# A change to a kernel

A Trainium2 kernel in raw Bass. Each change is traced through the code before it is run; then its result is given, and at the end why.

## The inputs

From the reference program:

~~~python
D_MODEL = 2048
BATCH = 1
SEQ = 256
DEPTH = 2
CHUNK = 64
N_LEFT_CHUNKS = 8
BAND = (N_LEFT_CHUNKS + 1) * CHUNK
A_HEADS = 16
A_HEAD_DIM = 64
A_WIDTH = A_HEADS * A_HEAD_DIM
MAX_REL = 128
N_REL = 2 * MAX_REL + 1
S5_WIDTH = D_MODEL // 2
S5_GROUP = 16
S5_GROUPS = S5_WIDTH // S5_GROUP
S5_STATE = 64
DT_MIN = 0.001
DT_MAX = 0.1
C_HEADS = 16
C_HEAD_DIM = 128
C_WIDTH = C_HEADS * C_HEAD_DIM
Q_BLOCK = 128
EVEN_MIX = A_WIDTH + S5_WIDTH
W_IN_EVEN = 3 * A_WIDTH + S5_WIDTH + A_WIDTH + S5_WIDTH
W_IN_ODD = 3 * C_WIDTH + C_WIDTH + C_HEADS
N_EVEN = (DEPTH + 1) // 2
N_ODD = DEPTH // 2
EPS = 1e-6
N_EVEN_2 = (DEPTH + 1) // 2
N_ODD_2 = DEPTH // 2
NORM_EPS = 1e-6
NEG_INF = -1e30
FORCE_SCORE = 1e30
TINY = 1e-30
D_A = D_MODEL
A_DK = 128
A_HEADS_2 = D_A // 128
A_DV = D_A // A_HEADS_2
A_QK = A_HEADS_2 * A_DK
A_CHUNK = 64
D_B = D_MODEL
B_HEADS = 16
B_DH = D_B // B_HEADS
B_KV = 4
B_HPG = B_HEADS // B_KV
B_KVW = B_KV * B_DH
CMP_LEN = 32
CMP_STRIDE = 16
SEL_LEN = 64
def setup_inputs(seed=0):
    out = dict(first_inputs(seed))
    for name, value in second_inputs(seed + 1).items():
        if name != "x":
            out[name + "_2"] = value
    return out
def setup_inputs(seed=0):
    import zlib
    import numpy as np
    out = dict(_drawn_inputs(seed))
    spreads = {}
    factors = {'norm_even_g': 3.808,
     's5_lambda_re': 64.0,
     's5_lambda_im': 33.88,
     's5_log_dt': 34.128,
     's5_b_re': 47.48,
     's5_b_im': 48.336,
     's5_c_re': 47.368,
     's5_c_im': 48.808,
     'w_glu': 3.265,
     'b_glu': 33.26,
     'norm_odd_g': 8.0}
    for name, (base, spread) in spreads.items():
        noise = np.random.default_rng([zlib.crc32(name.encode()), seed]).standard_normal(out[name].shape)
        drawn = base * np.exp(spread * noise) if base else spread * noise
        out[name] = __import__('jax').numpy.asarray(drawn.astype(out[name].dtype))
    for name, factor in factors.items():
        out[name] = (out[name] * factor).astype(out[name].dtype)
    return out
~~~

## The kernel

This version passes the check below. Parts that the changes do not touch are left out, as marked.

~~~python
from contextlib import ExitStack
import math
import numpy as np
import concourse.bass as bass
from concourse import mybir
F32 = mybir.dt.float32
U32 = mybir.dt.uint32
ALU = mybir.AluOpType
ACT = mybir.ActivationFunctionType
AX_X = mybir.AxisListType.X
P = 128
T = 256
D = 2048
KT = D // P
HALF = P
RING = 7
SLOTS = 12
# ... lines 18 to 21 left out
PAIRS = 8
EVEN = 2 * PAIRS
HEADS = 16
# ... lines 25 to 27 left out
NCMP = 15
N_BLOCKS = GROUPS * NCMP
EARLY_TILES = 7
FIRST_LATE = 18
CMP_LEN, CMP_STRIDE = 32, 16
RGB = 10
CHUNK = 64
LEVELS = 7
TB = 32
# ... lines 37 to 56 left out
def columns(spec):
    out, at = {}, 0
    for name, width in spec:
        out[name] = (at, width)
        at += width
    return out, at
PARAMS, N_PARAMS = columns([
    ("g_even", KT), ("g_odd", KT), ("g_final", KT), ("g_even2", KT), ("g_odd2", KT), ("g_final2", KT),
    ("lam_re", 32), ("lam_im", 32), ("log_dt", 32), ("d_skip", PAIRS), ("b_glu", PAIRS),
    ("b_forget", 1), ("lb", HEADS), ("gain", HEADS), ("pe_k", CMP_LEN), ("pe_v", CMP_LEN),
    ("rg", RGB * 16)])
RG_COLS = dict(w=0, b=4, ba=5, bi=6, lam=7)
CONSTS, N_CONSTS = columns([
    ("half_pi", 1), ("eps", 1), ("ident", P), ("ones", P), ("alibi", 384), ("causal", 384), ("alibi_c", 2 * NCMP),
    ("seen_c", 2 * NCMP), ("slopes", HEADS), ("time", T), ("level", NEAR * TB),
    ("chunk", T), ("pick", HEADS), ("round", 1)])
class Steps:
    def __init__(self, eng, sem):
        self.eng, self.sem = eng, sem
        self.base, self.n, self.i, self.per = 0, 0, 0, 0
    def mark(self, instruction):
        instruction.then_inc(self.sem, 1)
        self.n += 1
        return instruction
# ... lines 81 to 83 left out
        self.base, self.n, self.i, self.per = self.base + self.n, 0, i, per
    def leave(self, times):
        assert self.n == self.per, f"{self.sem}: {self.n} steps per turn, not {self.per}"
        self.base, self.n, self.i, self.per = self.base + times * self.per, 0, 0, 0
# ... lines 88 to 103 left out
def plan(phases):
    units = 0
    landed = [0] * SLOTS
    last = [0] * SLOTS
    for ph in phases:
        ph.base = units
        per = [0] * SLOTS
# ... lines 111 to 114 left out
        for ld in ph.loads:
# ... lines 116 to 118 left out
            ld.free0 = ph.base + prev[ld.slot] if ld.slot in prev else last[ld.slot]
# ... lines 120 to 122 left out
        ph.scratch_free = {s: last[s] for s in ph.scratch}
        for s in range(SLOTS):
            landed[s] += per[s] * ph.turns
            if s in prev:
                last[s] = ph.base + (ph.turns - 1) * ph.units + prev[s]
        units += ph.units * ph.turns
        for s in ph.scratch:
            last[s] = units
    return phases
def program(nc, a, out):
    with ExitStack() as ctx:
        def sb(name, shape, dt=F32):
            return ctx.enter_context(nc.sbuf_tensor(name, shape, dt))
        def signal(name):
            s = ctx.enter_context(nc.semaphore(name))
            signals.append(s)
            return s
        signals = []
        psum = ctx.enter_context(nc.psum_tensor("psum", [P, 8, 512], F32))
        bank = [psum[:, n, :] for n in range(8)]
# ... lines 143 to 151 left out
        def ccol(name, a0=0, width=None):
            c, w = CONSTS[name]
            return con[:, c + a0:c + a0 + (w - a0 if width is None else width)]
        ident, ones = ccol("ident"), ccol("ones")
# ... lines 156 to 164 left out
        skip = sb("skip", [P, T])
# ... lines 166 to 240 left out
        def at(slot, c0, c1):
            if slot == 11:
                return mix_flat[:, 8 * T + c0:8 * T + c1]
            if slot < RING:
                return ring[:, slot, c0:c1]
            if slot == 10:
                return ring[:, 3, HALF_SLOT + c0:HALF_SLOT + c1]
            if slot == 7:
                return ring[:, 6, HALF_SLOT + c0:HALF_SLOT + c1]
            return mix_flat[:, (20, 24)[slot - 8] * T + c0:(20, 24)[slot - 8] * T + c1]
# ... lines 251 to 256 left out
        def lower(slot):
            return at(slot, 0, HALF_SLOT)
        for f in (fast1, fast_odd, fast2, fast_nsa, fast3):
            f.spare, f.spare_slots = [lower(5), at(5, HALF_SLOT, SLOT), lower(6)], (5, 5, 6)
# ... lines 261 to 264 left out
        fast_e.spare, fast_e.spare_slots = [lower(5), at(5, HALF_SLOT, SLOT), wides[1][:, HALF_SLOT:SLOT]], (5, 5)
# ... lines 266 to 268 left out
        def weights(f, q, part, j):
            n0, n1, more = f.pairs[q]
            if j < 8:
                c = ((part % 2) * 8 + j) * P
                return at(f.ph.loads[n1 if part // 2 else n0].slot, c, c + P)
            c = (part * (f.kh - 8) + j - 8) * P
            return at(f.ph.loads[more].slot, c, c + P)
        def pieces(f, q):
            n0, n1, more = f.pairs[q]
            lo, hi = (f.ph.loads[n].slot for n in (n0, n1))
            out = [([lower(lo), at(lo, HALF_SLOT, SLOT), lower(hi), at(hi, HALF_SLOT, SLOT)],
                    [s[:, 0:HALF_SLOT] for s in f.spare])]
            if more is not None:
                e, w = f.ph.loads[more].slot, (f.kh - 8) * P
                out.append(([at(e, n * w, (n + 1) * w) for n in range(4)],
# ... lines 284 to 324 left out
        def tile(ph, n, t):
            return at(ph.loads[n].slot, t * P, (t + 1) * P)
# ... lines 327 to 375 left out
        span_low, decay_low = signal("span_low"), signal("decay_low")
        block_made, value_block_made, first_pair_form, last_form_made = (signal(n) for n in (
            "block_made", "value_block_made", "first_pair_form", "last_form_made"))
        near_made, near_picked, near_summed = (signal(n) for n in ("near_made", "near_picked", "near_summed"))
        blocks_made, att_far, att_ready = (signal(n) for n in ("blocks_made", "att_far", "att_ready"))
# ... lines 381 to 386 stand in the diff
        nkv_ready, near_ready, cur_kv = signal("nkv_ready"), signal("near_ready"), signal("cur_kv")
        xc_ready, rg_gated, rg_e, rg_log, rg_r, rg_a, rg_v, rg_s, rgg_tanh, rgg_used, rg_mixed = (
            signal(n) for n in ("xc_ready", "rg_gated", "rg_e", "rg_log", "rg_r", "rg_a", "rg_v", "rg_s", "rgg_tanh",
                                "rgg_used", "rg_mixed"))
        sp_in, sp_exp = signal("sp_in"), signal("sp_exp")
        s5 = sb("s5", [P, 4, 36])
# ... lines 393 to 401 left out
        cum_row = nc.dram_tensor("cum_row", (HEADS, T), F32, kind="Internal").ap()
# ... lines 403 to 419 left out
        def after(n):
            return n + CREDIT
# ... lines 422 to 430 left out
        def spans(eng, lv):
# ... lines 432 to 435 left out
            yield eng.tensor_tensor(dv[:, :, 0, :], ref, bv[:, :, 0, :], ALU.subtract)
            yield eng.tensor_tensor(dv[:, :, 1, :], bv[:, :, 1, :], ref, ALU.subtract)
        @block.sync
        def _(sp):
            def fill(ph, ld, i, first):
                if ld.src is None:
# ... lines 442 to 446 left out
                    for e in range(2):
                        rows = a["rel"][ds(2 * i + e, 1)].rearrange("a p n -> (a p) n")
                        sp.dma_start(ring[:, ld.slot, 512 + e * T:768 + e * T], rows)\
# ... lines 450 to 459 left out
                sp.dma_start(at(ld.slot, 0, ld.width), ld.src(i)).then_inc(landed[ld.slot], 16)
# ... lines 461 to 487 left out
        def _(pe):
# ... lines 489 to 497 left out
            def values(ph, i, n, dst, units=1):
                wait_load(pe, ph, i, n)
                for tt in range(2):
                    for k in range(KT):
                        mm = pe.matmul(dst[:, tt * P:(tt + 1) * P], h[:, k, tt * P:(tt + 1) * P], tile(ph, n, k),
# ... lines 503 to 532 left out
            def block_products(f, i, q, act, sums, sums_needed, late=None, banks_free=(), hooks=(), begun=0,
# ... lines 534 to 537 left out
                early, later = slice(0, P), slice(P, T)
# ... lines 539 to 611 left out
            def turn_probs(dst, src):
                for c in range(3):
                    mm = pe.transpose(dst[:, c * P:(c + 1) * P], src[:, c * P:(c + 1) * P], ident)
# ... lines 615 to 620 left out
            def drives(i):
# ... lines 622 to 624 left out
                for c in range(2):
                    for t in range(4):
                        rows = slice(32 * t, 32 * t + 32)
                        mm = pe.matmul(bank[DRIVE_BANKS[t]][:, c * T:(c + 1) * T], misc[rows, c * P:(c + 1) * P],
                                       uT[rows, :], start=True, stop=True)
# ... lines 630 to 646 left out
            def scores(i):
                all_reads(fast_e, i, 0)
                pe.wait_ge(bu_used, after(4 * i + 2))
                for c0, width, q0 in ((0, P, 0), (P, T, P)):
                    for e in range(2):
                        qk = slice(64 * e, 64 * e + 64)
# ... lines 653 to 699 left out
            last = PAIRS - 1
            pe.wait_ge(y_mixed, after(last))
# ... lines 702 to 704 left out
            mix_values(last)
            pe.wait_ge(later_read, after(5 * EVEN))
            glu_block(1, 0, 7)
            read_outs(last)
# ... lines 709 to 726 left out
            for k in range(KT):
                t = k % 4
                mm = pe.matmul(bank[6][32 * t:32 * t + 32, 0:T], at(7, 2 * k * HEADS, 2 * (k + 1) * HEADS), raw[:, k, :],
# ... lines 730 to 732 left out
            def two_heads(i, first):
# ... lines 734 to 754 left out
                if first:
                    wait_load(pe, odd1, 0, 1)
                    pe.wait_ge(later_read, after(5 * fast_odd.first))
                    for k in range(KT):
                        mm = pe.matmul(bank[4][:, 0:T], tile(odd1, 1, k), raw[:, k, :], start=k == 0, stop=k == KT - 1)
                        if k == 3:
                            pe.wait_ge(f_kept, after(1))
                            pe.matmul(bank[6][0:HEADS, T:2 * T], ccol("pick"), wide_a[:, 4, :], start=True, stop=True)\
# ... lines 763 to 776 left out
            def near_levels(j):
# ... lines 778 to 780 left out
                for lv in range(NEAR):
                    keys, queries = (kk, qs) if lv == NEAR - 1 else (wide_b[:, lv, :], wide_b[:, lv, :])
                    for b in range(2):
                        for r in range(4):
                            tokens = slice(b * P + r * TB, b * P + (r + 1) * TB)
# ... lines 786 to 789 left out
            def wide_levels(j):
                pe.wait_ge(att_ready, after(j))
                for b in range(2):
                    for r in range(2):
                        keys = slice(b * P + r * TB, b * P + (r + 1) * TB)
                        pe.matmul(bank[6][r * TB:(r + 1) * TB, (2 * b) * TB:(2 * b + 2) * TB], wide_b[:, 6, keys],
                                  wide_b[:, 6, b * P + 2 * TB:(b + 1) * P], start=True, stop=True)
                    for r in (0, 2):
                        keys = slice(b * P + r * TB, b * P + (r + 1) * TB)
# ... lines 799 to 805 left out
            def attend(j):
                v_pair = fast_h.number(j, 1)
                pe.wait_ge(att_ready, after(j + 1))
                pe.wait_ge(first_read, after(2 * v_pair + 2))
                pe.wait_ge(later_read, after(5 * v_pair + 5))
                vN = value_gate[:, 0, :]
                pe.matmul(bank[5][:, 0:P], small[:, 0:P], vN[:, 0:P], start=True, stop=True)
                pe.matmul(bank[5][:, P:T], small[:, P:T], vN[:, P:T], start=True, stop=False)
                pe.matmul(bank[5][:, P:T], far_part, vN[:, 0:P], start=False, stop=True).then_inc(ho_ready, 1)
            def turn_output(j, more=True):
                pe.wait_ge(att_ready, after(j + 2 if more else j + 1))
                pe.wait_ge(ho_norm, after(j + 1))
                for tt in range(2):
                    mm = pe.transpose(bank[4][:, tt * P:(tt + 1) * P], w6[:, 0, 0, tt * P:(tt + 1) * P], ident)
                mm.then_inc(ht_ready, 1)
            def levels(j):
                near_levels(j)
                wide_levels(j)
                far_keys(j)
            def output_and_attend(j, second):
                if not second:
                    turn_output(j - 1)
                attend(j)
            def head(i, first, second=False):
# ... lines 830 to 843 left out
                else:
                    j = i - 1
                    block_products(fast_h, i, 0, of_h, sums_h, 48, None, (),
                                   ((3, lambda: pe.wait_ge(block_made, after(i))), (7 if second else 5, lambda: levels(j))),
# ... lines 848 to 850 left out
                                    (3, lambda: pe.wait_ge(value_block_made, after(i)))),
                                   0, True, (last_form_made, after(i)))
            head(0, True)
            head(1, False, True)
            with pe.Fori(2, HEADS) as i:
# ... lines 856 to 873 stand in the diff
                pe.matmul(bank[0][:, 0:P], weights(fast_nsa, 0, 0, j), of_h(0, j, slice(0, P)), start=j == 0, stop=False)
            pe.wait_ge(cblk_ready, after(2))
            pe.wait_ge(values_windowed, after(1))
            for l in range(CMP_LEN):
                for n in range(2):
# ... lines 879 to 888 left out
            def turn_hidden():
                for n in range(2):
                    rows = slice(64 * n, 64 * n + N_BLOCKS)
                    pe.wait_ge(c_hidden, after(n + 1))
                    pe.transpose(bank[(7, 5)[n]][:, 0:N_BLOCKS], w3[rows, 0, 0:P], ident[rows, rows])\
                        .then_inc(c_turned, 1)
            def compress_out():
# ... lines 896 to 898 left out
                pe.matmul(bank[4][:, 0:GROUPS * NCMP], at(9, 0, P), w2[:, 0, 0:GROUPS * NCMP], start=True, stop=True)\
                    .then_inc(c_out, 1)
                pe.wait_ge(c_silu, after(2))
                for g in range(GROUPS):
                    mm = pe.matmul(bank[5][0:NCMP, g * P:(g + 1) * P], w2[:, 1, g * NCMP:(g + 1) * NCMP],
                                   at(9, P, 2 * P), start=True, stop=True)
# ... lines 905 to 921 left out
            def turn(i, e):
# ... lines 923 to 925 left out
                for tt in range(2):
                    mm = pe.transpose(bank[5 + tt][0:NCMP, 384:512], prob_c[:, tt, :], ident)
# ... lines 928 to 958 left out
            def rg_block(i, first):
                def gates():
# ... lines 961 to 963 left out
                    for g in range(2):
                        for e in range(2):
                            for c in range(2):
                                mm = pe.matmul(bank[6 + g][:, e * T:(e + 1) * T], at(7, (4 * g + 2 * e + c) * P,
# ... lines 968 to 993 left out
        def _(s):
            st = Steps(s, step_sem["act"])
            def norm(n, loaded=True):
                if not loaded:
                    st.mark(s.activation(unused[:, :], ccol("ones", 0, 1), ACT.Abs_reciprocal_sqrt))
                st.settle()
                s.wait_ge(sum_ready, after(n + 1))
                s.activation(rstd[:, :], bank[7][:, 0:T], ACT.Abs_reciprocal_sqrt, bias=ccol("eps"), scale=1.0 / D)\
                    .then_inc(rms_guess, 1)
            def norm_pair():
                st.mark(s.activation(unused[:, :], ccol("ones", 0, 1), ACT.Abs_reciprocal_sqrt))
# ... lines 1005 to 1009 left out
            def keep_raw(block, g, dst):
                s.activation(dst, block, ACT.Copy, scale=g).then_inc(raw_ready, 1)
            def first_reads(f, i, q, dst, added=None, between=None):
# ... lines 1013 to 1015 left out
                s.activation(kept, bank[f.bank(q)][:, 0:P], ACT.Copy).then_inc(first_read, 1)
# ... lines 1017 to 1021 left out
                s.activation(dst[:, 0, 0:P], bank[f.bank(q)][:, 0:P], ACT.Copy).then_inc(first_read, 1)
            def block_reads(f, turns, first, x_before, tail=None, g=None, x_raw=None, scaled=None,
# ... lines 1024 to 1033 left out
                def turn(n, final, between=None):
                    i = first + n
                    for q in range(2):
# ... lines 1037 to 1040 left out
                        if final and q:
                            for c in range(2):
                                if c:
                                    if scaled is None:
                                        st.mark(s.activation(unused[:, :], ccol("ones", 0, 1),
# ... lines 1046 to 1070 left out
            def exps(src, dst, neg, sums, scale=1.0):
                for tt, cols in ((0, slice(0, P)), (1, slice(P, 384))):
                    ins = s.activation(dst[:, cols], src[:, cols], ACT.Exp, bias=neg[tt], scale=scale,
                                       accum_out=sums[tt])
# ... lines 1075 to 1093 left out
            def angles(i):
                y = wide_b[:, 0:4, :]
                s.wait_ge(phase_ready, after(i))
                for t in range(4):
                    st.mark(s.activation(y[:, t, :], ccol("time"), ACT.Copy, scale=s5[:, 1, ds(4 * i + t, 1)]))
                st.settle()
                s.activation(turns[:, :, 0, :], y, ACT.Identity, bias=ccol("round")).then_inc(angle_made, 1)
            def rotations(i):
# ... lines 1102 to 1108 left out
                s.activation(trig[:, :, 1, :], trig[:, :, 1, :], ACT.Identity, scale=-2.0, bias=ccol("ones", 0, 1))\
# ... lines 1110 to 1115 left out
            def even_turn(i, first, last):
                st.enter(i if first else i - 1, 0 if last else 6)
# ... lines 1118 to 1120 left out
                s.activation(uT[:, :], bank[0 if first else 4][:, 0:T], ACT.Copy).then_inc(u_ready, 1)
                if not first:
                    first_reads(fast_e, i, 0, q_and_k, None, lambda: gelu(i - 1))
                if not last:
                    angles(i + 1)
                s.wait_ge(used, done(even1, i, 9))
                s.activation(vN[:, :], bank[0][:, 0:T], ACT.Copy).then_inc(v_ready, 1)
                def softmax():
# ... lines 1129 to 1132 left out
                    for e in range(2):
                        s.wait_ge(r_ready, after(2 * i + e + 1))
                        for tt, cols in ((0, slice(0, P)), (1, slice(P, 384))):
                            ins = s.activation(prob[:, e, cols], prob[:, e, cols], ACT.Copy, scale=pinv[:, e, tt:tt + 1])
                        ins.then_inc(p_ready, 1)
                first_reads(fast_e, i, 1, z_in, None, softmax)
                for e in range(2):
                    s.wait_ge(pt_ready, after(2 * i + e + 1))
                    s.activation(probT[:, e, :], bank[HEAD_BANKS[e]][:, 0:384], ACT.Copy).then_inc(pt_used, 1)
# ... lines 1142 to 1149 left out
                if not last:
                    rotations(i + 1)
                st.leave(PAIRS - 2 if not first and not last else 1)
# ... lines 1153 to 1169 left out
            s.activation(wide_a[:, 4, :], bank[6][:, 0:T], ACT.Copy).then_inc(f_kept, 1)
# ... lines 1171 to 1173 left out
            s.activation(fl[:, 3, :], fl[:, 2, :], ACT.Ln, bias=ccol("ones", 0, 1)[0:16, :]).then_inc(f_ln, 1)
            def two_heads(i, first):
# ... lines 1176 to 1186 left out
                s.activation(kept, bank[0][:, 0:P], ACT.Copy).then_inc(first_read, 1)
                for e in range(2):
                    s.wait_ge(pt_ready, after(2 * PAIRS + 2 * i + e + 1))
                    s.activation(probT[:, e, :], bank[5 + e][:, 0:384], ACT.Copy).then_inc(pt_used, 1)
                s.wait_ge(used, done(odd1, i, 26))
                s.activation(z_two[:, 0, 0:P], bank[0][:, 0:P], ACT.Copy).then_inc(first_read, 1)
# ... lines 1193 to 1207 left out
            def mixed(j):
                s.wait_ge(ht_ready, after(j + 1))
                s.activation(mix[:, ds(j, 1), :].rearrange("p a t -> p (a t)"), bank[4][:, 0:T], ACT.Copy,
                             scale=lbt[:, 3, ds(j, 1)]).then_inc(h_mixed, 1)
            def keep_weights(j):
# ... lines 1213 to 1215 left out
                s.activation(att[0:2 * TB, :, 2 * TB:P],
                             bank[6][0:2 * TB, 0:4 * TB].rearrange("p (b t) -> p b t", b=2), ACT.Copy)
                for r in (0, 2):
                    s.activation(att[r * TB:(r + 1) * TB, :, (r + 1) * TB:(r + 2) * TB],
                                 bank[6][r * TB:(r + 1) * TB, 4 * TB:6 * TB].rearrange("p (b t) -> p b t", b=2),
                                 ACT.Copy)
                s.wait_ge(att_far, after(j + 1))
                s.activation(far_part, bank[4][:, 0:P], ACT.Copy)
                s.wait_ge(near_summed, after(j + 1))
                for r in range(4):
                    rows = slice(r * TB, (r + 1) * TB)
                    ins = s.activation(att[rows, :, rows], summed[rows, :, :], ACT.Copy)
                ins.then_inc(att_ready, 1)
            def squares_of(j):
                s.wait_ge(ho_ready, after(j + 1))
                for tt in range(2):
                    st.mark(s.activation(w6[:, 1, 0, tt * P:(tt + 1) * P], bank[5][:, tt * P:(tt + 1) * P], ACT.Square,
                                         accum_out=stat[:, 0, tt, 0:1]))
            def log_of():
                st.settle()
                st.mark(s.activation(stat[:, 1, :, 0], stat[:, 0, :, 0], ACT.Ln, bias=ccol("eps"), scale=1.0 / P))
# ... lines 1237 to 1258 left out
            def first_head():
# ... lines 1260 to 1264 left out
                s.activation(value_gate[:, 0, :], bank[0][:, 0:T], ACT.Copy).then_inc(first_read, 2)
                decays_low(0)
                s.wait_ge(used, done(hgrn, 0, 14))
                s.activation(value_gate[:, 1, :], bank[1][:, 0:T], ACT.Copy).then_inc(later_read, 5)
# ... lines 1269 to 1287 left out
                    decays_low(i)
                first_reads(fast_h, i, 1, value_gate, None, between)
                decays_high(i)
                gate_of(i)
                st.leave(1 if second else HEADS - 2)
            first_head()
# ... lines 1294 to 1299 stand in the diff
            def tail_of_norm():
                log_of()
                guess_of()
            first_reads(fast_c, 0, 0, compressed_in[:, 0], None, tail_of_norm)
            mixed(HEADS - 1)
            first_reads(fast_c, 0, 1, compressed_in[:, 1])
            s.wait_ge(gates_made, after(1))
# ... lines 1307 to 1311 left out
            for n in range(2):
                rows = slice(64 * n, 64 * n + N_BLOCKS)
                s.wait_ge(used, done(cmp_w1, 0, 3 + n))
                s.activation(w3[rows, 0, 0:P], bank[3][rows, 0:P], ACT.Copy).then_inc(c_hidden, 1)
# ... lines 1316 to 1320 left out
            def keep_turned(i, e):
                s.wait_ge(pt_ready, after(s_base + 4 * i + e + 1))
                for tt in range(2):
                    s.activation(probT_c[0:NCMP, tt * P:(tt + 1) * P], bank[5 + tt][0:NCMP, 384:512], ACT.Copy)
                for b in range(2):
                    s.activation(probT[:, b, :], bank[5 + b][:, 0:384], ACT.Copy).then_inc(pt_used, 1)
            def head_exps(i, e):
                s.wait_ge(m_ready, after(s_base + 4 * i + e + 1))
                for tt in range(2):
                    s.activation(prob_c[:, tt, :], score_c[:, tt, :], ACT.Exp, bias=stat[:, 1, tt, 0:1], scale=P ** -0.5,
                                 accum_out=stat[:, 2, tt, 0:1])
# ... lines 1332 to 1342 left out
            def keep_compressed():
                s.wait_ge(c_out, after(1))
                s.activation(Kc[:, :], bank[4][:, 0:GROUPS * NCMP], ACT.Copy).then_inc(c_kept, 1)
                s.wait_ge(c_out, after(2))
                s.activation(Vc[0:NCMP, :, :], bank[5][0:NCMP, :].rearrange("p (g d) -> p g d", g=GROUPS), ACT.Copy)\
# ... lines 1348 to 1371 left out
            def rg_block(i, first):
# ... lines 1373 to 1376 left out
                if not first:
# ... lines 1378 to 1380 left out
                    s.activation(kept, bank[3][:, 0:P], ACT.Copy).then_inc(first_read, 1)
# ... lines 1382 to 1390 left out
                if not first:
                    s.wait_ge(used, done(rg, i, 12))
                    s.activation(z_rg[:, 0, 0:P], bank[3][:, 0:P], ACT.Copy).then_inc(first_read, 1)
# ... lines 1394 to 1411 left out
        def _(g):
# ... lines 1413 to 1416 left out
            def state(i, t):
# ... lines 1418 to 1420 left out
                g.tensor_tensor(states5(t, 1), w9[:, 0, :], w8[:, 1, :], ALU.subtract).then_inc(state_ready, 1)
            def turn_inputs(i):
# ... lines 1423 to 1440 left out
                g.tensor_scalar(skip[:, :], uT[:, :], slope[:, 0:1], None, ALU.mult).then_inc(skip_made, 1)
                st.mark(g.tensor_tensor(c_in[:, 0, :], c_tmp[:, 0, :], c_tmp[:, 1, :], ALU.subtract))
# ... lines 1443 to 1456 left out
            rows = cum_row.rearrange("(e n) t -> n e t", e=2)
            g.dma_start(cum_two, rows[0:1].to_broadcast([P, 2, T])).then_inc(cum_in, 16)
            def masks(i):
                causal = ccol("causal")
# ... lines 1461 to 1467 left out
            with g.Fori(0, TWO_HEADS - 1) as i:
                masks(i)
                g.wait_ge(ck_ready, after(4 * i + 4))
                g.dma_start(cum_two, rows[ds(i + 1, 1)].to_broadcast([P, 2, T])).then_inc(cum_in, 16)
            masks(TWO_HEADS - 1)
            def high_spans(i):
# ... lines 1474 to 1481 left out
                last = bv[:, :, 0, CHUNK - 1:CHUNK].to_broadcast([P, 2, CHUNK])
                g.tensor_tensor(dv[:, :, 0, :], last, bv[:, :, 0, :], ALU.subtract).then_inc(span_ready, 1)
                g.tensor_copy(dv[:, :, 1, :], bv[:, :, 1, :]).then_inc(span_ready, 1)
                far = wide_a[:, LEVELS, :]
                c64 = [slice(CHUNK * n, CHUNK * (n + 1)) for n in range(4)]
# ... lines 1487 to 1512 left out
            blocks(g, 1, slice(0, CMP_LEN), slice(0, GROUPS - 1)).then_inc(values_windowed, 1)
# ... lines 1514 to 1519 left out
            with g.Fori(0, GROUPS) as i:
                st.enter(i, 1)
                g.wait_ge(near_ready, after(3 * HPG * i))
                st.mark(g.tensor_copy(slope[:, :], ccol("slopes")[:, ds(HPG * i, HPG)]))
# ... lines 1524 to 1529 left out
                for e in range(HPG):
                    g.wait_ge(m_ready, after(s_base + 4 * i + e))
                    apart(g)
                    g.tensor_scalar(near_low, ccol("alibi")[:, 0:P], slope[:, e:e + 1], None, ALU.mult)\
                        .then_inc(near_ready, 1)
                    g.tensor_scalar(near_high[:, :], ccol("alibi")[:, P:384], slope[:, e:e + 1], None, ALU.mult)\
                        .then_inc(near_ready, 1)
                    g.tensor_scalar(near_c[:, :, :].rearrange("p a n -> p (a n)"), ccol("alibi_c"),
# ... lines 1538 to 1540 left out
        def _(v):
# ... lines 1542 to 1734 left out
            v.tensor_tensor(lbt[:, 0, :], pcol("lb"), pcol("lb"), ALU.subtract).then_inc(sp_in, 1)
# ... lines 1736 to 1825 left out
            def y_sum(i):
                v.wait_ge(y_ready, after(4 * i + 4))
                v.wait_ge(skip_made, after(i + 1))
                v.tensor_tensor(gz[:, :], bank[5][:, T:2 * T], skip[:, :], ALU.add).then_inc(y_used, 1)
# ... lines 1830 to 1956 left out
            def two_heads(i, first, last):
# ... lines 1958 to 1989 left out
                if last:
# ... lines 1991 to 1995 left out
                if last:
# ... lines 1997 to 2045 left out
            def sums_of_logs(i, between=None):
                v.wait_ge(hf_ln, after(i + 1))
                then(v.tensor_tensor(w5[:, 0, :], w8[:, 0, :], w8[:, 1, :], ALU.add))
                v.tensor_tensor_scan(w5[:, 1, :], ccol("chunk"), w5[:, 0, :], 0.0, ALU.mult, ALU.add)\
# ... lines 2050 to 2074 left out
            def pick_levels(j):
# ... lines 2076 to 2078 left out
                mask = ccol("level").bitcast(U32).rearrange("p (l t) -> p l t", l=NEAR).unsqueeze(2)\
# ... lines 2080 to 2092 left out
            def output_norm(j):
# ... lines 2094 to 2102 left out
                for tt in range(2):
                    cols = slice(tt * P, (tt + 1) * P)
                    ins = v.scalar_tensor_tensor(w6[:, 0, 0, cols], bank[5][:, cols], stat[:, 3, tt, 0:1],
                                                 head_of(j)[:, cols], ALU.mult, ALU.mult)
                ins.then_inc(ho_norm, 1)
            def two_forms(i, q, first=False):
# ... lines 2109 to 2115 left out
                (b11, b21, b12, b22), (t2, t1, t4) = pieces(fast_h, q)[0]
                then(v.tensor_tensor(t1, b12, b11, ALU.subtract))
                v.tensor_tensor(t2, b22, t1, ALU.subtract).then_inc(forms_made, 2)
            def new_block():
                (b11, b21, b12, b22), _ = pieces(fast_h, 0)[0]
                v.tensor_tensor(b12, b12, b22, ALU.subtract).then_inc(block_made, 1)
            def last_form(i):
                v.wait_ge(used, done(hgrn, i, 6))
                (b11, b21, b12, b22), (t2, t1, t4) = pieces(fast_h, 1)[0]
                v.tensor_tensor(t4, b21, t2, ALU.subtract).then_inc(last_form_made, 1)
            def value_block(i):
                (b11, b21, b12, b22), _ = pieces(fast_h, 1)[0]
                v.wait_ge(forms_made, after(2 * fast_h.number(i, 1) + 2))
                v.tensor_tensor(b12, b12, b22, ALU.subtract).then_inc(value_block_made, 1)
            def first_pair_last(i):
                v.wait_ge(forms_made, after(2 * fast_h.number(i, 0) + 2))
                v.wait_ge(used, done(hgrn, i, -1))
                (b11, b21, b12, b22), (t2, t1, t4) = pieces(fast_h, 0)[0]
                v.tensor_tensor(t4, b21, t2, ALU.subtract).then_inc(first_pair_form, 1)
            def head(i, second, last):
# ... lines 2136 to 2163 left out
                if not last:
# ... lines 2165 to 2168 left out
                if not last:
# ... lines 2170 to 2189 left out
            head(HEADS - 1, False, True)
            output_gate(HEADS - 1)
            output_norm(HEADS - 2)
            (b11, b21, b12, b22), (t2, t1, t4) = pieces(fast_c, 0)[0]
            for n in range(2):
                v.wait_ge(landed[cmp_in.loads[n].slot], cmp_in.loads[n].land0)
# ... lines 2196 to 2204 stand in the diff
            output_norm(HEADS - 1)
            def final_scale(k0, k1):
                for k in range(k0, k1):
                    st.mark(v.scalar_tensor_tensor(x[:, k, :], x[:, k, :], pcol("g_final", k, 1), sq[:, 0, :], ALU.mult,
                                                   ALU.mult))
            most, all_lengths = slice(0, GROUPS - 1), slice(0, CMP_LEN)
            for q in range(GROUPS):
# ... lines 2212 to 2220 left out
                elif q == 3:
                    blocks(v, 0, slice(FIRST_LATE, CMP_LEN), most)
# ... lines 2223 to 2229 left out
            blocks(v, 0, slice(0, FIRST_LATE), most)
# ... lines 2231 to 2233 left out
            blocks(v, 0, all_lengths, slice(GROUPS - 1, GROUPS)).then_inc(cblk_ready, 1)
            fifth_sum(fast_c, 0, GROUPS - 1, compressed_in[:, GROUPS - 1])
            v.wait_ge(later_read, after(5 * last_pair + 5))
            blocks(v, 1, all_lengths, slice(GROUPS - 1, GROUPS)).then_inc(cblk_ready, 1)
            v.wait_ge(values_windowed, after(1))
            sums(sums_nsa, h[:, 0:8, :], h[:, 8:16, :], 48, range(2))
            (b11, b21, b12, b22), (t2, t1, t4) = pieces(fast_nsa, 0)[0]
# ... lines 2241 to 2243 left out
            then(v.tensor_tensor(t1, b12, b11, ALU.subtract))
            v.tensor_tensor(t2, b22, t1, ALU.subtract).then_inc(forms_made, 1)
            then(v.tensor_tensor(b12, b12, b22, ALU.subtract))
# ... lines 2247 to 2263 left out
            def head_max(i, e):
# ... lines 2265 to 2268 left out
                for tt in range(2):
                    st.mark(v.tensor_tensor_reduce(score_c[:, tt, :], bank[3 + tt][:, (0, 384)[tt]:(0, 384)[tt] + NCMP],
                                                   near_c[:, tt, :], 1.0, -3e38, ALU.add, ALU.max,
                                                   stat[:, 0, tt, 0:1]))
                for b in range(2):
                    for tt, (cols, mask) in enumerate(((slice(0, P), near_low), (slice(P, 384), near_high[:, :]))):
                        at_ = slice(cols.start + (NCMP, 0)[b], cols.stop + (NCMP, 0)[b])
                        st.mark(v.tensor_tensor_reduce(score[:, b, cols], bank[3 + b][:, at_], mask, 1.0, -3e38,
                                                       ALU.add, ALU.max, stat[:, 0, tt, 1 + b:2 + b]))
                st.settle()
                v.tensor_scalar(stat[:, 1, :, :], stat[:, 0, :, :], -P ** -0.5, None, ALU.mult).then_inc(m_ready, 1)
            def head_probs(i, e):
# ... lines 2281 to 2283 left out
                for tt in range(2):
                    st.mark(v.scalar_tensor_tensor(prob_c[:, tt, :], prob_c[:, tt, :], stat[:, 3, tt, 0:1],
                                                   ccol("seen_c", tt * NCMP, NCMP), ALU.mult, ALU.mult))
# ... lines 2287 to 2299 left out
            def nsa_group(i, first, last):
                def pair(q, dst, head=None, late=None, more=True):
# ... lines 2302 to 2308 left out
                    elif last:
# ... lines 2310 to 2320 left out
                    elif last:
# ... lines 2322 to 2412 left out
            def rg_block(i, last):
# ... lines 2414 to 2426 left out
                if last:
# ... lines 2428 to 2432 left out
                if last:
# ... lines 2434 to 2452 left out
def shape_constants():
    c = np.zeros((P, N_CONSTS), np.float32)
    def put(name, value):
        at, width = CONSTS[name]
        c[:, at:at + width] = value
    put("half_pi", math.pi / 2)
    put("ident", np.eye(P))
    put("ones", 1.0)
    q = np.arange(P)[:, None]
    far = np.concatenate([q - np.arange(P)[None, :], P + q - np.arange(T)[None, :]], 1)
    put("alibi", np.where(far >= 0, -far, FAR))
    put("causal", np.where(far >= 0, 0.0, NEG))
    last = CMP_STRIDE * np.arange(NCMP)[None, :] + CMP_LEN - 1
    far = np.concatenate([q - last, P + q - last], 1)
    put("alibi_c", np.where(far >= 0, -far, np.where(far[:, [0, NCMP]].repeat(NCMP, 1) >= 0, FAR, 0.0)))
    put("seen_c", far >= 0)
    put("slopes", 2.0 ** (-8.0 * np.arange(1, HEADS + 1) / HEADS))
    put("time", np.arange(T))
    key, query = np.arange(P)[:, None] % TB, np.arange(TB)[None, :]
    levels = []
    for lv in range(NEAR - 1):
        m = 1 << lv
        levels.append((key // (2 * m) == query // (2 * m)) & (key // m % 2 == 0) & (query // m % 2 == 1))
    levels.append(key == query)
    put("level", np.concatenate(levels, 1))
    put("chunk", np.arange(T) % CHUNK != 0)
    put("eps", EPS)
    put("round", ROUND)
    put("pick", np.tile(np.eye(2 * HEADS)[:, 0:HEADS], (4, 1)))
    return c
def lay_out(i):
    def col(v, width):
        return np.reshape(v, (width, P)).T
    def cut(w, first, width=P):
        b = w[:, first:first + width]
        return b.reshape(-1, P, width).transpose(1, 0, 2).reshape(P, -1)
    def series(w, firsts):
        return np.stack([np.stack([cut(w, f) for f in turn]) for turn in firsts])
    def packed(w, blocks, ktiles, turns):
        b = np.stack([cut(w, P * n) for n in range(blocks)])
        b = b.reshape(turns, blocks // turns, P, ktiles, P).transpose(0, 1, 3, 2, 4)
        b = b.reshape(turns, -1, TILES, P, P).transpose(0, 1, 3, 2, 4)
        return np.ascontiguousarray(b.reshape(turns, -1, P, TILES * P))
    par = np.zeros((P, N_PARAMS), np.float32)
    def put(name, value):
        at, width = PARAMS[name]
        par[:, at:at + width] = value
    put("g_even", col(i["norm_even_g"][0], KT))
    put("g_odd", col(i["norm_odd_g"][0], KT))
    put("g_final", col(i["final_norm_g"], KT))
    put("g_even2", col(i["norm_w_2"][0], KT))
    put("g_odd2", col(i["norm_w_2"][1], KT))
    put("g_final2", col(i["final_norm_w_2"], KT))
    put("lam_re", col(i["s5_lambda_re"][0], 32))
    put("lam_im", col(i["s5_lambda_im"][0], 32))
    put("log_dt", col(np.repeat(i["s5_log_dt"][0], 64), 32))
    put("d_skip", col(i["s5_d"][0], PAIRS))
    put("b_glu", col(i["b_glu"][0], PAIRS))
    par[0:HEADS, PARAMS["b_forget"][0]] = i["b_forget"][0]
    put("lb", col(i["hgrn_lb_logits_2"][0], HEADS))
    put("gain", col(i["hgrn_norm_w_2"][0], HEADS))
    put("pe_k", i["cmp_pe_k_2"][0].T)
    put("pe_v", i["cmp_pe_v_2"][0].T)
    rgp = np.stack([*i["rg_conv_w_2"][0], i["rg_conv_b_2"][0], i["rg_b_a_2"][0], i["rg_b_i_2"][0],
                    i["rg_lambda_2"][0]])
    put("rg", rgp.reshape(8, RGB * 2, P).transpose(2, 1, 0).reshape(P, -1))
    rb = i["rel_bias"][0][:, ::-1]
    reach = rb.shape[1] // 2
    rev = np.concatenate([np.repeat(rb[:, :1], T - 1 - reach, 1), rb, np.repeat(rb[:, -1:], T - 1 - reach, 1)], 1)
    rel = np.stack([rev[:, P - 1 - p:P - 1 - p + T] for p in range(P)], 1)
    bc = np.zeros((PAIRS, P, 4, P), np.float32)
    for turn in range(PAIRS):
        for gl in range(8):
            g, t, e = 8 * turn + gl, gl // 2, gl % 2
            rows, states, chans = slice(16 * gl, 16 * gl + 16), slice(64 * e, 64 * e + 64), slice(16 * gl, 16 * gl + 16)
            bc[turn, rows, 0, states] = i["s5_b_re"][0, g].T
            bc[turn, rows, 1, states] = i["s5_b_im"][0, g].T
# ... lines 2530 to 2534 left out
    most, rest = (halves[:, s].reshape(-1, D) for s in (slice(0, 8), slice(8, RGB)))
    we, wo, w2 = i["w_in_even"][0], i["w_in_odd"][0], i["even_w_in_2"][0]
    out = dict(
        xT=np.ascontiguousarray(i["x"][0].T).reshape(KT, P, T), params=par, consts=shape_constants(),
        rel=np.ascontiguousarray(rel), s5_bc=bc.reshape(PAIRS, P, 4 * P),
# ... lines 2540 to 2543 left out
        w_forget=np.pad(cut(wo, 8192, HEADS).reshape(P, KT, HEADS), ((0, 0), (0, 0), (0, HEADS)))
# ... lines 2545 to 2549 left out
        w_gates=np.pad(cut(w2, 13312, 48), ((0, 0), (0, P - 48)))[None, None],
        w_cmp_in=series(w2, [[at + P * n for n in range(GROUPS) for at in (10240, 10752)]]),
        w_cmp1=np.stack([i[f"cmp_w1_{c}_2"][0].reshape(2, TILES, P, P)[half].transpose(1, 0, 2).reshape(P, -1)
                         for c in "kv" for half in range(2)])[None],
        w_cmp2=np.concatenate([i["cmp_w2_k_2"][0], i["cmp_w2_v_2"][0]], 1)[None, None],
# ... lines 2555 to 2557 left out
        w_out3=np.concatenate([blocks(half) for half in i["even_w_out_2"][0].reshape(2, D, D)]),
        w_rg=series(i["odd_w_in_2"][0], [[256 * n, 256 * n + P, 2560 + 256 * n, 2560 + 256 * n + P]
                                         for n in range(RGB)]),
        w_rgg=np.stack([i["rg_w_a_2"][0], i["rg_w_i_2"][0]], 1)
# ... lines 2562 to 2565 left out
    return {k: np.ascontiguousarray(v) for k, v in out.items()}
def kernel(**inputs):
# ... lines 2568 to 2570 left out
    arrays = lay_out({k: np.asarray(v) for k, v in inputs.items()})
# ... lines 2572 to 2575 left out
    return np.ascontiguousarray(r.results[0]["yT"].reshape(D, T).T)[None]
~~~

## The check

Each version is built for the chip and then run in the instruction-level simulator with its race detector on. The run must end, and the outputs must be finite and agree with the reference within bounds. A version can fail by a data race, a semaphore race, a deadlock, NaN or inf, wrong values, a read of memory that it has not written, or a refusal by the build. The simulator fills memory that was never written with NaN and refuses most reads of bytes that still belong to an earlier tile.

## Change 1, to the kernel above

~~~diff
--- before.py
+++ after.py
@@ -381,6 +381,7 @@
         ho_ready, ho_guess, ho_norm, ht_ready, h_mixed = (signal(n) for n in (
             "ho_ready", "ho_guess", "ho_norm", "ht_ready", "h_mixed"))
         gate_exp = signal("gate_exp")
+        gate_parts, parts_kept, first_block_made = (signal(n) for n in ("gate_parts", "parts_kept", "first_block_made"))
         gates_made, values_windowed = signal("gates_made"), signal("values_windowed")
         cblk_ready, c_tanh, c_silu, c_out, c_kept, c_hidden, c_turned = (signal(n) for n in (
             "cblk_ready", "c_tanh", "c_silu", "c_out", "c_kept", "c_hidden", "c_turned"))
@@ -856,18 +857,27 @@
                 head(i, False)
             last = HEADS - 1
             wait_load(pe, gates, 0, 0)
-            for tt in range(2):
-                for k in range(KT):
-                    mm = pe.matmul(bank[7][:, tt * P:(tt + 1) * P], h[:, k, tt * P:(tt + 1) * P],
-                                   at(10, k * 48, k * 48 + P), start=k == 0, stop=k == KT - 1)
-                if tt == 0:
-                    levels(last)
-            mm.then_inc(gates_made, 1)
+            for k in range(KT):
+                rows = slice(64 * (k % 2), 64 * (k % 2) + 64)
+                mm = pe.matmul(bank[7][rows, T:2 * T], at(10, k * 48, k * 48 + 64), h[:, k, :], start=k < 2,
+                               stop=k >= KT - 2)
+                if k >= KT - 2:
+                    mm.then_inc(gate_parts, 1)
+            levels(last)
             turn_output(last - 1)
-            attend(last)
+            def add_gate_parts():
+                pe.wait_ge(parts_kept, after(1))
+                for tt in range(2):
+                    for n in range(2):
+                        rows = slice(64 * n, 64 * n + 48)
+                        mm = pe.matmul(bank[7][:, tt * P:tt * P + 48], skip[rows, tt * P:(tt + 1) * P],
+                                       ident[rows, rows], start=n == 0, stop=n == 1)
+                mm.then_inc(gates_made, 1)
             for q in range(GROUPS):
                 block_products(fast_c, 0, q, of_h, sums_h, 48, None, (),
-                               ((6, lambda: turn_output(last, False)),) if q == 0 else ())
+                               ((1, add_gate_parts), (2, lambda: attend(last)),
+                                (3, lambda: pe.wait_ge(first_block_made, after(1))),
+                                (6, lambda: turn_output(last, False))) if q == 0 else ())
             wait_load(pe, nsa, 0, 0)
             pe.wait_ge(first_read, after(2 * fast_nsa.first))
             for j in range(EARLY_TILES):
@@ -1294,6 +1304,8 @@
             head(1, True)
             with s.Fori(2, HEADS) as i:
                 head(i, False)
+            s.wait_ge(gate_parts, after(2))
+            s.activation(skip[:, :], bank[7][:, T:2 * T], ACT.Copy).then_inc(parts_kept, 1)
             keep_weights(HEADS - 1)
             mixed(HEADS - 2)
             squares_of(HEADS - 1)
@@ -2196,9 +2208,9 @@
             v.wait_ge(used, done(hgrn, HEADS - 1, 10))
             st.mark(v.tensor_tensor(t1, b12, b11, ALU.subtract))
             pick_levels(HEADS - 1)
-            st.mark(v.tensor_tensor(b12, b12, b22, ALU.subtract))
             st.settle()
             v.tensor_tensor(t2, b22, t1, ALU.subtract).then_inc(forms_made, 1)
+            v.tensor_tensor(b12, b12, b22, ALU.subtract).then_inc(first_block_made, 1)
             v.wait_ge(decay_ready, after(HEADS))
             fourth_form(fast_c, 0, 0)
             first_sum(fast_c, 0, 0)
~~~

### Trace

1. The diff, hunk by hunk.
 - Signals: adds `gate_parts`, `parts_kept` and `first_block_made`.
 - Tensor engine, gates: the token-major product in `bank[7][:, 0:T]` becomes a gate-major one in `bank[7][rows, T:2 * T]`. `levels(last)` follows it.
 - Tensor engine, hooks: `add_gate_parts` transposes `skip` into bank 7 at hook 1, `attend(last)` moves to hook 2, a wait on `first_block_made` stands at hook 3, and `turn_output(last, False)` stays at 6.
 - Scalar engine: copies `bank[7][:, T:2 * T]` into `skip` ahead of `keep_weights(HEADS - 1)`.
 - Vector engine: the in-place `b12` subtraction moves behind the `forms_made` increment and gets its own increment.

2. Is the new gates product well formed? The stationary operand is 128 × 64 and the moving one is 128 × 256. The output is 64 partitions × 256 columns.
 - k = 0 writes rows 0 to 63 with start. k = 1 writes rows 64 to 127 with start. k = 2 and k = 7 accumulate on rows 0 to 63 and 64 to 127. k = 14 and k = 15 stop and each increment `gate_parts`, giving 2.
 - The two open groups lie in quadrants 0–1 and 2–3. The Trainium skill's PSUM page makes a zero region the bank times the quadrants written, so the start at k = 1 leaves the even group's bits alone.
 - Both groups use all 128 array rows and differ only in column tile, which that page allows in one bank.

3. Are the weight columns in bounds and written? k = 0 reads columns 0 to 63 and k = 15 reads 720 to 783. `w_gates` holds 16 · 48 = 768 columns plus 80 of padding, 848 in all. Result rows 48–63 and 112–127 hold foreign but finite products. The later slices `64 * n` to `64 * n + 48` take only rows 0–47 and 64–111, so the spare rows drop out.

4. Who writes `skip` before it is read? The scalar engine waits `gate_parts` at `after(2)`, copies all 128 × 256 values and increments `parts_kept` on the copy. The tensor engine waits `after(1)` before reading. The earlier printed users are the gpsimd multiply and `y_sum` of the even phase, which feed the chain leading to these heads. Any alias of `skip` would be in lines left out, so none is assumed.

5. Can the scalar wait stall the chain? Its increments come before `levels(last)` on the tensor queue. `levels(last)` needs `att_ready` at `after(15)`, already supplied by earlier heads. `turn_output(14)` needs 16, which `keep_weights(15)` supplies after the new copy. No cycle forms.

6. Can moving `attend(last)` stall it? `squares_of(15)` waits `ho_ready` at 16 and stands before the `first_reads` of the compressed phase. The tensor engine reaches hook 2 without a printed need for those reads. At hook 2 it needs `att_ready` 16 and reads of the last head's value pair, all earlier on their queues. Hook 6 waits `ho_norm` 16. The vector engine reaches `output_norm(15)` after `first_sum`. The previous arrangement had the same hook-6 dependency, while the earlier products now include the attention at hook 2. The printed lines show no cycle.

7. Is `b12` changed before its product? `t1` reads the raw `b12`, then `st.settle()` stands before the `t2` and `b12` instructions. `t2 = b22 - t1` does not read `b12`, so the two neighbouring vector instructions are independent. `first_block_made` rises on the write and is awaited at hook 3. The head code awaits `block_made` at index 3 for the identical operation, which identifies the first consumer of the changed block.

8. Bank 7 reuse: could the final writes meet the scalar read? `parts_kept` is incremented by the completed copy, and the transposes start only after it. The `gates_made` increment rides on the last matmul, and the scalar reader waits for it. The engine-to-engine accesses are ordered.

9. What do the four final matmuls do to one another? For tt = 0:
 - n = 0: stationary `skip[0:48, 0:128]`, moving `ident[0:48, 0:48]`, output `bank[7][:, 0:48]`, start.
 - n = 1: stationary `skip[64:112, 0:128]`, moving `ident[64:112, 64:112]`, output the same 128 × 48 words, stop.
 - tt = 1 repeats this at columns 128 to 175.
 The arithmetic is right: the sum of the even and odd k partials, transposed to tokens on partitions.

10. Are n = 0 and n = 1 kept apart? The operands start at partitions 0 and 64, so they sit in disjoint row groups. Nothing between them waits; the only wait is `parts_kept` before the loop, and the only increment follows the fourth matmul. Is queue order enough? The Trainium skill's TensorE page says matmuls in different row groups run concurrently, starting about 4 ns apart. Its PSUM page says different row tiles cannot access one bank at the same time, that software must order them, and that such a pair raises a collision (at 4 or more fp32 columns per matmul). Here 48 columns in all four quadrants of bank 7 are hit by both. Matmuls completing in program order does not remove the overlap.

11. Does other code treat this as a constraint? `drives` puts its 32-row operands in `bank[DRIVE_BANKS[t]]`, and `turn_hidden` sends its 64-row halves to banks 7 and 5. The forget sum reduces four partition blocks by one full-row matmul with `pick`. These sites are consistent with a separation the new loop lacks, though they prove no simulator rule.

12. Weighing: data values, shapes, the `b12` handshake and the hook waits hold on printed lines. The remaining fault is two adjacent unordered row-tile writes into the same words of bank 7, present for both tt. It is expected as a PSUM bank conflict before any output comparison; the uncertainty is whether the checker models row-tile overlap on one queue.

Verdict before the run: it fails with a data race (chance of passing: 40 in 100).

### Result

The version failed with a data race.

~~~text
PsumBankConflict: PSUM bank conflict (core 0): PE WRITE(psum) and the earlier PE WRITE(psum) both use PSUM bank 7, partitions 0-31, and nothing orders them: the earlier instruction is PE instruction #7161 and engine PE is only synchronized with PE instructions through #7150. PSUM collision: two Tensor Engine matmuls from different row tiles (stationary operands at SBUF partitions 0 and 64, tiling mode 64x128) write the same PSUM bank quadrant (partitions 0-127 and 0-127) without ordering. The PE array runs different row tiles of one tiling mode concurrently; on trn2 this is NRT error 1004 (PSUM_COLLISION) at 4 or more fp32 columns per matmul and silently wrong sums at 1-2 columns.
Prior Instruction I-3532 :  PE Matmult wait:S[parts_kept]>=13 out=[dt.float32@psum_set+3584:[[4096, 128], [1, 48]]] in=[dt.float32@con_set+2:[[1823, 48], [1, 48]], dt.float32@skip_set:[[256, 48], [1, 128]]] start_tensor_calc=True stop_tensor_calc=False tile_size=(64, 128) tile_position=(0, 0) 
Current Instruction I-3533 :  PE Matmult out=[dt.float32@psum_set+3584:[[4096, 128], [1, 48]]] in=[dt.float32@con_set+116738:[[1823, 48], [1, 48]], dt.float32@skip_set+16384:[[256, 48], [1, 128]]] start_tensor_calc=False stop_tensor_calc=True tile_size=(64, 128) tile_position=(64, 0) 
~~~

## Trying a fix

Step 10 found this fault. I-3532 is n = 0 of `add_gate_parts` (`skip` at partition 0) and I-3533 is n = 1 (partition 64); both have 64-row tiles and write bank 7. Both matmuls must use one row tile, so that queue order suffices.

~~~diff
--- before.py
+++ after.py
@@ -870,7 +870,6 @@
                 for tt in range(2):
                     for n in range(2):
-                        rows = slice(64 * n, 64 * n + 48)
-                        mm = pe.matmul(bank[7][:, tt * P:tt * P + 48], skip[rows, tt * P:(tt + 1) * P],
-                                       ident[rows, rows], start=n == 0, stop=n == 1)
+                        mm = pe.matmul(bank[7][:, tt * P:tt * P + 48], skip[:, tt * P:(tt + 1) * P],
+                                       ident[:, 64 * n:64 * n + 48], start=n == 0, stop=n == 1)
                 mm.then_inc(gates_made, 1)
             for q in range(GROUPS):
~~~

Both matmuls now span all 128 rows, so no second row tile exists. The columns of `ident` from 64 * n still select rows 0–47 and 64–111, and the two products accumulate. The other rows of `skip` are written and finite, so zeros cancel them. Counts and space stay the same. The remaining risk is a hidden fault in the moved attention, the gates reader or the `first_block_made` handshake; passing is likely. Chance of passing: 83 in 100.

The patched version passed the check.

The run confirms that full-row operands remove the reported conflict and that values, waits and counts pass together; the `first_block_made` hunk was not tested alone, and the patched version was not run on a chip. The patch cures the fault without adding a wait, giving up only the 64-row operands. The cause's "must use one row tile" is too strong: a wait for the completion of each of the four matmuls before the next would do, and so would separate banks, as in `turn_hidden`, if the two halves were added afterwards. No other printed place needs mending.

## Why change 1 failed

The deciding rule stands in the message and in the Trainium skill's PSUM page: different row tiles may not access one bank quadrant at the same time, and software must order them. Before the change, each gates matmul took all 128 rows of `h` and of the weights, so writes to one output came from a single row tile and queue order sufficed. A chip would be harmed too: that page measures error 1004 for such writes. This kernel on a chip: not run.

The trace in hindsight. The trace's forecast of a data race was right. Steps 9 and 10 decided it, and both hold. Step 3's numbers recount: 16 · 48 = 768, plus 80 is 848, and k = 15 ends at column 783. The result settles step 12's doubt whether row-tile overlap on one queue is modelled. The pass of the patched version supports steps 4 to 7 in the simulator. Step 4 left aliases of `skip` open because of left-out lines, and step 6 leaned on a comparison with the previous arrangement. Step 7 inferred the first consumer of `b12` from the head code.

To carry over. When a change lets matmuls or transposes take fewer than all 128 rows, check whether two of them in one tiling mode use different row tiles while their outputs share a PSUM bank and quadrant, whether or not they accumulate or touch the same words; queue order and start/stop flags do not order such writes.
